# A change to a kernel

A Trainium2 kernel in raw Bass. Each change is traced through the code before it is run; then its result is given, and at the end why.

## The inputs

From the reference program:

~~~python
D_MODEL = 1024
BATCH = 1
SEQ = 512
DEPTH = 2
N_A = DEPTH // 2
N_B = DEPTH - N_A
N_VRES = max(N_A - 1, 0)
HEAD_DIM = 64
N_HEADS = D_MODEL // HEAD_DIM
D_FF = 4 * D_MODEL
DECAY_LORA = 64
AAA_LORA = 64
MV_LORA = 32
GATE_LORA = 160
Q_BLOCK = 128
N_MOD = 6
NORM_EPS = 1e-6
GN_EPS = 64e-5
L2_EPS = 1e-12
CTX_LEN = 256
GRID_W = 64
N_MIXERS = 2
EXPAND = 2
D_INNER = EXPAND * D_MODEL
MLSTM_HEADS = 4
MLSTM_HEAD_DIM = D_INNER // MLSTM_HEADS
CHUNK = 64
CONV_K = 3
FOURIER_GROUPS = 8
FOURIER_GROUP_DIM = D_INNER // FOURIER_GROUPS
N_MLSTM_LAYERS = (DEPTH + 1) // 2
N_FOURIER_LAYERS = DEPTH // 2
LAST_MLSTM = ((DEPTH - 1) // N_MIXERS) * N_MIXERS
EPS = 1e-6
H = MLSTM_HEADS
DH = MLSTM_HEAD_DIM
_drawn_inputs = setup_inputs
def setup_inputs(seed=0):
    out = dict(first_inputs(seed))
    for name, value in second_inputs(seed + 1).items():
        if name != "x":
            out[name + "_2"] = value
    return out
def setup_inputs(seed=0):
    import zlib
    import numpy as np
    out = dict(_drawn_inputs(seed))
    spreads = {}
    factors = {'rw_w1': 8.0,
     'rw_w2': 8.0,
     'rw_kk': 3.925,
     'rw_ka': 3.745,
     'rw_lnw': 4.175,
     'rw_lnb': 6.234,
     'kv_norm_g': 8.0,
     'kv_mod_b': 8.0,
     'kv_kg': 8.0,
     'fx_qg': 8.0,
     'm_conv_b_2': 2.97,
     'm_b_i_2': 8.0}
    for name, (base, spread) in spreads.items():
        noise = np.random.default_rng([zlib.crc32(name.encode()), seed]).standard_normal(out[name].shape)
        drawn = base * np.exp(spread * noise) if base else spread * noise
        out[name] = __import__('jax').numpy.asarray(drawn.astype(out[name].dtype))
    for name, factor in factors.items():
        out[name] = (out[name] * factor).astype(out[name].dtype)
    return out
~~~

## The kernel

This version passes the check below. Parts that the changes do not touch are left out, as marked.

~~~python
from contextlib import ExitStack
import numpy as np
import concourse.bass as bass
from concourse import mybir
F32 = mybir.dt.float32
F32R = mybir.dt.float32r
ACT = mybir.ActivationFunctionType
ALU = mybir.AluOpType
AX = mybir.AxisListType
ds = bass.ds
P = 128
T = 512
D = 1024
KT = D // P
# ... lines 15 to 19 left out
CH = 64
# ... lines 21 to 28 left out
NORM_EPS, GN_EPS = 1e-6, 64e-5
# ... lines 30 to 32 left out
def blocks(w, width=256, kt=8):
# ... lines 34 to 37 left out
    out = np.zeros((b.shape[0], P, BLK), w.dtype)
    out[:, :, :kt * width] = b
    return out
def padded(w, rows, n):
    out = np.zeros((rows, n), np.asarray(w).dtype)
    out[:w.shape[0], :w.shape[1]] = w
    return out
def stream(x):
# ... lines 46 to 50 left out
    lora_w, lora_a = np.zeros((1, P, BLK), np.float32), np.zeros((1, P, BLK), np.float32)
    lora_w[0, :64, :D] = x["rw_w2"][0]
    lora_a[0, 64:, :D] = x["rw_a2"][0]
    a1 = np.zeros((D, P), np.float32)
# ... lines 55 to 75 left out
    made = [("made", f"qk{h}", np.zeros((1, P, BLK), np.float32)) for h in range(4)]
# ... lines 77 to 85 left out
def head_weights(x):
    wif = np.asarray(x["m_w_if_2"][0])
    gate = np.zeros((4, P, 12, GW), wif.dtype)
# ... lines 89 to 101 left out
def vectors(x):
# ... lines 103 to 120 left out
    bias = np.zeros((P, 1), np.float32)
    for d in range(2):
        bias[64 * d:64 * d + 4, 0] = x["m_b_i_2"][0, d]
        bias[64 * d + 32:64 * d + 36, 0] = x["m_b_f_2"][0, d]
    v["bif"] = bias
# ... lines 126 to 128 left out
def constants():
    c = {}
    i = np.arange(P)
# ... lines 132 to 137 stand in the diff
    c["eye"] = i[:, None] % CH == t[None]
    c["centre"] = np.eye(P) - same / 64
    c["keep"] = np.tile(np.arange(T) % CH != 0, (P, 1))
# ... lines 141 to 145 left out
    c["lows"] = np.where(i[:, None] % 32 < 16, 0.0, -1.0)
    gate_row = 64 * (t[None, :16] // 8) + 32 * (t[None, :16] // 4 % 2) + t[None, :16] % 4
    c["gates"] = np.zeros((P, P))
# ... lines 149 to 156 stand in the diff
    return {k: np.asarray(v, np.float32) for k, v in c.items()}
def folded_channels():
    order = [np.concatenate([np.arange(P), [P], np.arange(2 * P - 1, P, -1)]) + 2 * P * g for g in range(ET // 2)]
# ... lines 160 to 172 left out
def layout(x):
    seq = stream(x)
    vec, con = vectors(x), constants()
    ch, tok = dft_tables()
    query, key, qk_gates, value_gates = head_weights(x)
    arrays = {
        "wst": np.concatenate([b for kind, _, b in seq if kind == "split"]),
        "wqt": query, "wkt": key, "gqk": qk_gates, "gv": value_gates,
        "vec": np.concatenate(list(vec.values()), 1),
        "con": np.concatenate(list(con.values()), 1),
        "xT": np.ascontiguousarray(np.asarray(x["x"])[0].T.reshape(KT, P, T).transpose(1, 0, 2)),
# ... lines 184 to 191 left out
    vat, cat = {}, {}
    for table, parts in ((vat, vec), (cat, con)):
        at = 0
# ... lines 195 to 197 left out
    return arrays, plan, vat, cat
# ... lines 199 to 204 left out
class Engine:
# ... lines 206 to 212 left out
    def up16(self, sem):
        self.made[sem] = self.made.get(sem, 0) + 16
        self.latest = sem
        return sem, 16
# ... lines 217 to 220 left out
    def last(self):
        return self.latest, self.book.base.get(self.latest, 0) + self.made[self.latest]
    def need(self, sem, k=1):
# ... lines 224 to 236 left out
        def at(start, step, i):
            return {s: start.get(s, 0) + (i * step[s] if step[s] else 0) for s in step}
# ... lines 239 to 243 left out
class Signal:
    def __init__(self, label, handle):
        self.label, self.handle, self.base, self.made = label, handle, 0, 0
    def inc(self):
        self.made += 1
        return self.handle, 1
    def dma(self):
        self.made += 16
        return self.handle, 16
    def at(self, n):
        return self.handle, self.base + n
# ... lines 255 to 259 left out
    def sem(self, name):
        if name not in self.sems:
            self.sems[name] = self.ctx.enter_context(self.nc.semaphore(name))
        return self.sems[name]
# ... lines 264 to 284 left out
def program(nc, A, out, plan, vat, cat):
    ctx = ExitStack()
    with ctx:
        book = Book(nc, ctx)
        PE, AC, VE, GP, SP = book.engines
        sem = book.sem
        signal = book.flag
        def fixed(name, shape, dt=F32):
# ... lines 293 to 299 left out
        vec = fixed("vec_sb", [P, A["vec"].shape[1]])
        con = fixed("con_sb", [P, A["con"].shape[1]])
        started = fixed("started", [P, len(LAGGED)])
        mod = [fixed(f"mod{i}", [P, 48]) for i in range(2)]
# ... lines 304 to 306 left out
        coef = fixed("coef", [P, 8, KT])
# ... lines 308 to 316 left out
        def tiles(name, at, n=None, dt=F32, shape=None):
            shape = shape or [P, n, T]
            words = int(np.prod(shape[1:]))
            assert at * T + words <= NT * T, (name, at, words, NT)
            if name not in named:
                named[name] = nc.alloc_sbuf_tensor_at(name, shape, dt, offset=off0 + at * 2048)
            return named[name]
        ps = ctx.enter_context(nc.psum_tensor("ps", [P, 8, 512], F32))
        def V(name, i=None, n=1):
            at, width = vat[name]
            return vec[:, at:at + width] if i is None else vec[:, at + i:at + i + n]
        def C(name):
            at, width = cat[name]
            return con[:, at:at + width]
        ident, ones, head = C("ident"), C("ones"), C("head")
        raws = [kind for kind, _, n in plan for _ in range(n)]
        source, firsts, at = [], {}, {"split": 0, "made": 0}
# ... lines 334 to 347 left out
        def load_weights(sp, upto):
            upto = min(upto, len(raws))
            while sent["dma"] < upto:
                r = sent["dma"]
                if r < RAW:
                    sp.dma_start(wraw[:, r], A["wst"][r]).then_inc(w_full[r], 16)
                    sent["dma"] += 1
                    continue
                if raws[r] == "made":
                    sp.wait_ge(qk_stored, 64 * (source[r] + 1))
                    sp.wait_ge(w_split, r - RAW + 1)
                    sp.dma_start(wraw[:, r % RAW], d_qk[source[r]]).then_inc(w_full[r % RAW], 16)
                    sent["dma"] += 1
                    continue
                n = 1
                while r + n < upto and raws[r + n] == "split":
                    n += 1
                turns, c0, w0 = n // 2, r - RAW + 1, source[r]
                def one(k, i):
                    sp.wait_ge(w_split, c0 + k + 2 * i)
                    sp.dma_start(wraw[:, (r + k) % RAW], A["wst"][ds(w0 + k + 2 * i, 1)].rearrange(
                        "a p c -> (a p) c")).then_inc(w_full[(r + k) % RAW], 16)
                if turns > 1:
                    with sp.Fori(0, turns) as i:
                        one(0, i)
                        one(1, i)
                    rest = range(2 * turns, n)
                else:
                    rest = range(n)
                for k in rest:
                    one(k, 0)
                sent["dma"] += n
# ... lines 380 to 382 left out
        def in_quarters(pool, q, s, f, quarter_high, quarter_split):
            for n in range(4):
                c = slice(n * BLK // 4, (n + 1) * BLK // 4)
                made, count = (quarter_high, n + 1) if n < 3 else (sem("w_high"), q + 1)
                pool.tensor_tensor(whi[:, s, c], wraw[:, f, c], C("zero").broadcast_to([P, BLK // 4]), ALU.add).then_inc(made, 1)
# ... lines 388 to 411 left out
                        o = pool.tensor_tensor(whi[:, s, c], wraw[:, f, c], C("zero").broadcast_to([P, width]), ALU.add)
# ... lines 413 to 535 left out
        sq = tiles("sq", 28, 4)
        stat = fixed("stat", [P, 2, 4])
        def square(e, k, src, squared, summed, ring=None):
            if k >= 4:
                e.wait_ge(*summed.at(k - 3))
            e.activation((sq if ring is None else ring)[:, k % 4], src, ACT.Square).then_inc(*squared.inc())
        def square_sum(e, k, squared, summed, ring=None, to=7, n=4):
            e.wait_ge(*squared.at(k + 1))
            for t in range(n):
                o = e.matmul(ps[:, to, t:t + 1], (sq if ring is None else ring)[:, k % 4, P * t:P * t + P], ones[:, 0:1],
                             start=k == 0 and t == 0, stop=k == KT - 1, skip_group_check=True)
            o.then_inc(*summed.inc())
        def root(e, rooted, at=7):
            e.activation(stat[:, 0], ps[:, at, :4], ACT.Sqrt, bias=C("epsn"), scale=1.0 / D).then_inc(*rooted.inc())
        def inverse_root(e, rooted, inverted):
            e.wait_ge(*rooted.at(1))
            e.reciprocal(stat[:, 1], stat[:, 0]).then_inc(*inverted.inc())
        def spread_root(e, inverted, spread):
            e.wait_ge(*inverted.at(1))
            for t in range(4):
                o = e.matmul(ps[:, 7, P * t:P * t + P], stat[:, 1, t:t + 1].broadcast_to([P, P]), ident,
                             start=True, stop=True)
            o.then_inc(*spread.inc())
        def norm_of_x(gain, shift, fresh=True):
            rooted, inverted, spread = signal("rooted"), signal("inverted"), signal("root_spread")
            scaled, rounded, parted = signal("x_scaled"), signal("x_rounded"), signal("x_parted")
            def on_pe(e):
                if fresh:
                    spread_root(e, inverted, spread)
            def on_act(e, beside=None):
                if fresh:
                    root(e, rooted)
                if beside is not None:
                    beside()
                for k in range(KT):
                    e.wait_ge(*scaled.at(k + 1))
                    e.activation(hh[:, k], ps[:, 4 + k % 3], ACT.Identity, bias=shift(k)).then_inc(*rounded.inc())
            def on_dve(e):
                if fresh:
                    inverse_root(e, rooted, inverted)
                    e.wait_ge(*spread.at(1))
                for k in range(KT + 1):
                    if k < KT:
                        if k >= 3:
                            e.wait_ge(*parted.at(k - 2))
                        e.scalar_tensor_tensor(ps[:, 4 + k % 3], x_sb[:, k], gain(k), ps[:, 7], ALU.mult,
                                               ALU.mult).then_inc(*scaled.inc())
                    if k:
                        e.wait_ge(*rounded.at(k))
                        e.scalar_tensor_tensor(hl[:, k - 1], ps[:, 4 + (k - 1) % 3], shift(k - 1),
                                               hh[:, k - 1].bitcast(F32), ALU.add, ALU.subtract).then_inc(*parted.inc())
            return on_pe, on_act, on_dve, lambda k: [parted.at(k + 1)]
        def gains(e, j, g, scale):
            e.scalar_tensor_tensor(coef[:, j], scale, 1.0, g, ALU.add, ALU.mult).then_inc(*VE.up(sem("dve")))
# ... lines 590 to 593 left out
        def load_query(e, u):
            e.dma_start(query_w[:, u % 2].rearrange("p k c -> p (k c)"), A["wqt"][u]).then_inc(query_in[u % 2], 16)
        def load_key(e, h):
            e.dma_start(key_w.rearrange("p k t -> p (k t)"), A["wkt"][h]).then_inc(key_in, 16)
            e.dma_start(qk_gate_w[:].rearrange("p a k c -> p (a k c)"), A["gqk"][h]).then_inc(qk_gate_in, 16)
# ... lines 599 to 621 left out
        def fold_turn(pe, u, bank_):
            return pe.matmul(ps[:, bank_, P:P + GW], fold_rows[:], C("stack"), start=True, stop=True)
        def qk_read_out(act, u, bank_):
            h, m = u // 4, u % 4
            if m == 0:
                act.wait_ge(qk_gate_in, 16 * (h + 1))
                act.activation(qk_gate_w[:, 1], qk_gate_w[:, 1], ACT.Copy, scale=KS).then_inc(gate_scaled, 1)
# ... lines 629 to 654 left out
                act.wait_ge(fold_read, u + 2)
                act.dma_start(d_fold[h], fold_out[:].rearrange("p m c -> p (m c)")).then_inc(fold_stored, 16)
        x_sb = tiles("x", 0, KT)
# ... lines 658 to 700 stand in the diff
                chain = sem("dve")
                dve.memset(hpad[:, :, 0:1], 0.0).then_inc(*VE.up(chain))
                dve.wait_ge(*row_ready.at(1))
                for n in range(8):
                    dve.wait_ge(*first_in[n].at(16))
# ... lines 706 to 715 stand in the diff
        hid, hidh, hidl = tiles("hid", 0, 1), tiles("hidh", 2, 1, F32R), tiles("hidl", 3, 1, F32R)
        hidg, ksq = tiles("hidg", 0, 2), tiles("ksq", 0, 2)
        sgh, sgl = tiles("sgh", 4, 2, F32R), tiles("sgl", 6, 2, F32R)
# ... lines 719 to 725 left out
                      for n, at in (("a", 17), ("b", 33), ("c", 57)))
        rwkv_inputs = ("wr", "w1a1", "g1", "w2", "wk", "a2", "wv")
        MIX_ORDER = (0, 1, 4, 5, 2, 3)
# ... lines 729 to 735 stand in the diff
            kk_squared, kk_summed = signal("kk_squared"), signal("kk_summed")
            kk_rooted, kk_inverted, kk_spread = signal("kk_rooted"), signal("kk_inverted"), signal("kk_spread")
            gain_made, keys_made, scanned = signal("gain_made"), signal("keys_made"), signal("scanned")
            decays, decayed, step = signal("decays_made"), signal("tile_decayed"), signal("own_step")
            small = signal("small_tables")
# ... lines 741 to 743 left out
            def kkw(k):
                return V("pair", 5 * k)
# ... lines 746 to 751 left out
            def _(sp):
                load_key(sp, 0)
# ... lines 754 to 759 stand in the diff
            @block.tensor
            def _(pe):
                def full(name, n, width, j, after=lambda i: None):
                    buf, first = mix_to[j], KT * MIX_ORDER.index(j)
                    for i in range(n):
                        if i == 0 and width == 256:
                            block_by_tile(pe, firsts[name][1], buf[0], buf[1], lambda k: [mix_ready.at(first + k + 1)])
                        else:
                            block_of(pe, firsts[name][1] + i, 0, buf[0], buf[1], KT, width,
                                     tile_ready=(lambda k: mix_ready.at(first + k + 1)) if i == 0 else None)
                        after(i)
# ... lines 771 to 776 stand in the diff
                        pe.matmul(ps[b:b + GW, 7], C("slide")[:, c:c + GW], ksq[:, k % 2], start=k < 4,
                                  stop=k >= 4).then_inc(*kk_summed.inc())
                def spread(g):
# ... lines 780 to 785 left out
                full("wr", 4, 256, 0)
# ... lines 787 to 790 left out
                full("g1", 1, 256, 5)
# ... lines 792 to 797 left out
                full("wk", 4, 256, 2, lambda i: kk_sums(2 * i - 2, 2 * i - 1) if i else None)
# ... lines 799 to 801 left out
                for n in range(KT):
# ... lines 803 to 805 left out
                    if n == 0:
                        spread(0)
                    if n + 1 < KT:
# ... lines 809 to 817 stand in the diff
                    if n >= 2:
                        dve.wait_ge(*mix_ready.at(n - 1))
                    dve.scalar_tensor_tensor(ps[:, 5 + n % 2], hpad[:, k, :T], V(f"mu{j}", k), ps[:, 3 + n % 2],
# ... lines 821 to 841 left out
                def scan(g):
                    dve.wait_ge(*read_done(12 + g))
                    dve.tensor_tensor_scan(cum[:, g], C("keep"), cum[:, g], 0.0, ALU.mult, ALU.add).then_inc(*scanned.inc())
                def inverse_lengths():
# ... lines 846 to 852 left out
                    dve.scalar_tensor_tensor(kk_rows[:], kk_rows[:].bitcast(F32), C("lows"), kk_len[:], ALU.mult,
                                             ALU.add).then_inc(*kk_inverted.inc())
                def decay(g):
# ... lines 856 to 862 left out
                    else:
                        dve.wait_ge(*small.at(4))
# ... lines 865 to 874 left out
                    stepped(dve.tensor_tensor(chunked(rx), chunked(rx), at, ALU.mult))
                    dve.wait_ge(*step.at(n))
# ... lines 877 to 892 stand in the diff
                dve.tensor_scalar(one_ka, V("pair")[:, 1::5], -1.0, 1.0, ALU.mult, ALU.add).then_inc(*small.inc())
                mixing_all(1, 0)
# ... lines 895 to 897 left out
                    rr = slice(64 * n, 64 * n + 64)
                    hidden_low(n, hid[rr, 0], hidl[rr, 0], hidh[rr, 0])
# ... lines 900 to 905 stand in the diff
                for b in range(2):
                    dve.memset(ep[:, b, :, 0:1], 1.0).then_inc(*small.inc())
                inverse_lengths()
                for g in range(KT):
                    decay(g)
            @block.scalar
# ... lines 912 to 923 stand in the diff
                def round_mix():
                    n = highs[0]
# ... lines 926 to 928 left out
                def high(n):
                    for _ in range(n):
                        if parts_made[0] < len(mixes):
                            keep()
                        round_mix()
                def read_out(dst, func, bias=0.0, rows=slice(0, P)):
                    b = bank()
                    act.wait_ge(*AC.need(acc_ready))
                    act.activation(dst, ps[rows, b], func, bias=bias).then_inc(*AC.up(acc_free[b]))
                def hidden(x, func, hi, rows=slice(0, P)):
                    read_out(x, func, rows=rows)
                    act.wait_ge(*AC.last())
# ... lines 941 to 944 left out
                def pair_of(g):
                    if g >= 2:
                        act.wait_ge(*kk_spread.at(g - 1))
                    two = C("bands")[:, 2 * g:2 * g + 2].rearrange("p (h c) -> p h c", c=1).broadcast_to([P, 2, CH])
                    act.activation(kk_pairs[:, g % 2].rearrange("p (h c) -> p h c", h=2), two, ACT.Copy).then_inc(*kk_paired.inc())
                def decays_of(g):
                    if g:
                        act.wait_ge(*keys_made.at(g))
                    act.activation(ps[:, 4], a_sb[:, g], ACT.Identity, bias=one_ka[:, g:g + 1],
                                   scale=V("pair", 5 * g + 1)).then_inc(*gain_made.inc())
                    if g == 0:
                        act.wait_ge(*small.at(2))
                    act.wait_ge(*scanned.at(g + 1))
                    if g >= 2:
                        act.wait_ge(*decayed.at(2 * (g - 1)))
                    c = cum[:, g].rearrange("p (c t) -> p c t", t=CH)
# ... lines 961 to 976 stand in the diff
                high(4)
                hidden_half(0, ACT.Tanh)
                high(4)
                hidden_half(1, ACT.Copy)
                act.wait_ge(*hid_ready.at(2))
                for n in range(2):
                    high(3)
                    hidden(hidg[:, n], ACT.Sigmoid, sgh[:, n])
                high(2)
                def root_lengths():
                    act.wait_ge(*kk_summed.at(KT))
                    act.activation(kk_len[:], ps[:, 7], ACT.Sqrt).then_inc(*kk_rooted.inc())
                for g in range(KT):
                    read_out(cum[:, g], ACT.Sigmoid, V("w0", g))
                    if g == 3:
# ... lines 992 to 997 stand in the diff
                    read_out(k_sb[:, k], ACT.Copy)
                    act.wait_ge(*AC.last())
                    if k >= 2:
                        act.wait_ge(*kk_summed.at(k - 1))
                    act.activation(ksq[:, k % 2], k_sb[:, k], ACT.Square, scale=kkw(k)).then_inc(*kk_squared.inc())
                for g in range(KT):
                    read_out(a_sb[:, g], ACT.Sigmoid, V("a0", g))
                    if g == 2:
                        root_lengths()
                act.wait_ge(*AC.last())
                decays_of(0)
                decays_of(1)
                for g in range(KT):
                    act.wait_ge(*decays.at(2 * g + 2))
                    read_out(v_sb[:, g], ACT.Copy)
                    if g + 2 < KT:
                        pair_of(g + 2)
# ... lines 1015 to 1048 left out
        def s_units(*pairs):
            return [(("SP", p), "v") for p in pairs]
# ... lines 1051 to 1072 left out
        before = {name: order[i - 7][0] for i, (name, _) in enumerate(order) if i >= 7}
        for p in (5, 6, 7):
            before["SP", p] = "SP", p - 3
            unit_bank["SP", p] = unit_bank["SP", p - 3]
        def linear(e, name, xhi, xlo, part=(0, None), nk=8, width=256, **kw):
# ... lines 1078 to 1084 left out
            def two(f, i):
                for j in range(2):
                    block_of(f, q + j, 2 * i, xhi, xlo, nk, width, **kw)
            PE.loop(e, (hi - lo) // 2, two)
        def one_of(buf, i):
            return buf[:, ds(i, 1)].rearrange("p a t -> p (a t)")
        def add_to_x(e, gate, n=KT):
            def four(f, i):
                for j in range(4):
                    b = bank()
                    f.wait_ge(*VE.need(acc_ready))
                    xt = one_of(x_sb, 4 * i + j)
# ... lines 1097 to 1099 left out
        def add_to_x_once(e, gate, squared, added, spare):
            for m in range(KT):
                b = bank()
                e.wait_ge(*VE.need(acc_ready))
                e.scalar_tensor_tensor(x_sb[:, m], ps[:, b], gate(m), x_sb[:, m], ALU.mult,
# ... lines 1105 to 1113 left out
        def squares_of_x(e, squared, added, spare, beside=None):
            for k in range(KT):
# ... lines 1116 to 1122 left out
                e.activation(square_at(k, spare), x_sb[:, k], ACT.Square).then_inc(*squared.inc())
        def add_square(e, k, squared, added, spare):
            if not 0 < k < KT - 1:
                return
            e.wait_ge(*squared.at(k + 1))
# ... lines 1128 to 1135 left out
        def summed_blocks(e, block, squared, added, summed, beside=None):
# ... lines 1137 to 1142 left out
            e.wait_ge(*squared.at(KT))
            sum_of(e, sq_last, 0, False, True).then_inc(*summed.inc())
        yg = tiles("yg", 24, 2)
        phase_start()
        with nc.Block() as block:
# ... lines 1148 to 1152 left out
            inverted, inv_out, inv_in = signal("blocks_inverted"), signal("inverse_out"), signal("inverse_in")
# ... lines 1154 to 1159 left out
            squared, added, summed = signal("x_squared"), signal("square_added"), signal("square_summed")
            row_in, row_ready = signal("cond_row_in"), signal("cond_row_ready")
# ... lines 1162 to 1164 left out
            def load_cond(e, n):
                if n >= 8:
                    e.wait_ge(*cond_used.at(n - 7))
                e.dma_start(cond_w[n % 8][:].rearrange("p m k -> p (m k)"),
                            A["wcond"][MOD0 + 8 + n]).then_inc(*cond_in[n % 8].dma())
            def project_sync(sp):
# ... lines 1171 to 1175 left out
                sp.wait_ge(*by_dve.at(nth["SP", 3][1]))
                sp.dma_start(row[:], A["crow"][0]).then_inc(*row_in.dma())
                sp.wait_ge(*by_dve.at(nth["SP", 7][1]))
# ... lines 1179 to 1183 left out
            def gate_tile(pe, n):
                pe.wait_ge(*by_dve.at(nth["SP" if n < 2 else "Y", n if n < 2 else 4 + n][1]))
                block_of(pe, firsts["g2"][1], 0, sgh, sgl, 2, D, m0=n, mn=1, tell=n == 0)
            def project_tensor(pe):
                block_of(pe, firsts["g2"][1], 0, sgh, sgl, 2, D, m0=4, mn=4, tell=False)
                pe.wait_ge(*by_dve.at(nth["SP", 7][1]))
# ... lines 1190 to 1201 left out
            def project_scalar(act):
                for k in range(KT):
                    act.wait_ge(*AC.need(acc_free[k % NACC]))
                    act.activation(hh[:, k], yg[:, k % 2], ACT.Copy).then_inc(*AC.up(sem("rounded")))
                    if k == 5:
                        act.wait_ge(*row_in.at(16))
                        act.wait_ge(*by_dve.at(nth["SP", 7][1]))
                        act.activation(row_at, row[:], ACT.Silu).then_inc(*row_ready.inc())
                qk_read_out(act, 7, 6)
                act.dma_start(x_sb[:], A["xT"]).then_inc(*AC.up16(sem("x_again")))
# ... lines 1212 to 1216 left out
            def project_vector(dve, finish):
                chain = sem("dve")
                def cond_block(n):
                    if n == 0:
                        dve.wait_ge(*row_ready.at(1))
# ... lines 1222 to 1227 left out
                for k in range(KT + 1):
                    if k < KT:
# ... lines 1230 to 1233 left out
                        dve.wait_ge(*by_dve.at(nth["SP", k][1]))
# ... lines 1235 to 1245 left out
                dve.scalar_tensor_tensor(gate, gate, 1.0, V("modb0", 16, 8), ALU.add, ALU.add).then_inc(*VE.up(chain))
                dve.wait_ge(*VE.last())
                dve.wait_ge(*VE.need(sem("x_again"), 16))
                for m in range(KT):
# ... lines 1250 to 1257 left out
                    if m == 4:
                        dve.wait_ge(*cond_used.at(12))
                        dve.tensor_tensor(mod[0][:, 24:40], mod[0][:, 24:40], V("modb0", 24, 16), ALU.add).then_inc(*VE.up(chain))
                        dve.wait_ge(*VE.last())
# ... lines 1262 to 1265 left out
            def _(sp):
                def bonus_out(d):
                    sp.wait_ge(*by_dve.at(nth["BS", 2 * d + 1][1]))
                    sp.dma_start(d_vb[:, 2 * d:2 * d + 2], arena[:, 65 + 2 * d:67 + 2 * d]).then_inc(*vb_out[d].dma())
                def blocks_out(hf):
                    sp.wait_ge(*by_dve.at(nth["GB", 4 * hf + 3, 1][1]))
                    src = arena[:, A_t(4 * hf):A_t(4 * hf) + 4].rearrange("p a (i t) -> p (a i) t", t=CH)
                    for q in range(4):
                        dst = d_blk[hf, 32 * q:32 * q + 32].rearrange("i (s t) -> s i t", t=32)
                        sp.dma_start(dst, src[32 * q:32 * q + 32, :, 32 * (q % 2):32 * (q % 2) + 32]).then_inc(*blk_out.dma())
                def blocks_in(hf):
                    sp.wait_ge(*blk_out.at(64 * (hf + 1)))
                    sp.dma_start(tt.rearrange("p s t -> p (s t)"), d_blk[hf]).then_inc(*blk_in.dma())
                def inverse_back(hf):
                    sp.wait_ge(*inverted.at(hf + 1))
                    sp.dma_start(d_inv[hf], tt.rearrange("p s t -> p (s t)")).then_inc(*inv_out.dma())
                    sp.dma_start(d_turn[hf], tn.rearrange("p s t -> p (s t)")).then_inc(*inv_out.dma())
# ... lines 1283 to 1286 left out
                    for q in range(4):
                        src = d_inv[hf, 32 * q:32 * q + 32].rearrange("i (s t) -> s i t", t=32)
                        sp.dma_start(dst[32 * q:32 * q + 32, :, 32 * (q % 2):32 * (q % 2) + 32], src).then_inc(*inv_in.dma())
                    for q in (0, 2):
                        src = d_turn[hf, 32 * q:32 * q + 32].rearrange("i (s t) -> s i t", t=32)
                        sp.dma_start(t11[hf][32 * q:32 * q + 32].rearrange("p (i t) -> p i t", t=32),
                                     src).then_inc(*inv_in.dma())
# ... lines 1294 to 1305 left out
                sp.dma_start(arena[:, 25:33], d_vb).then_inc(*vb_in.dma())
# ... lines 1307 to 1311 left out
            def _(pool):
# ... lines 1313 to 1315 left out
                for hf in HALVES:
# ... lines 1317 to 1325 left out
                    pool.tensor_copy(tn, tt.rearrange("p s t -> p t s")).then_inc(*inverted.inc())
# ... lines 1327 to 1559 left out
            def _(act):
# ... lines 1561 to 1607 left out
                def y_squares(hf):
                    for p in range(4 * hf, 4 * hf + 4):
# ... lines 1610 to 1612 left out
                        act.activation(ysq[:, p % 2], arena[:, YV_t(p)], ACT.Square).then_inc(*y_squared.inc())
                    act.wait_ge(*y_summed.at(4 * hf + 4))
                    act.activation(ylen, ps[:, 7, P * hf:P * hf + P], ACT.Sqrt, bias=C("epsg"),
                                   scale=1.0 / 64).then_inc(*y_rooted.inc())
                def y_pairs():
                    act.wait_ge(*vb_out[3].at(16))
                    for p in range(KT):
                        two = C("heads")[:, 2 * p:2 * p + 2].rearrange("p (h c) -> p h c", c=1).broadcast_to([P, 2, CH])
                        act.activation(ypairs[:, p].rearrange("p (h c) -> p h c", h=2), two, ACT.Copy).then_inc(*y_paired.inc())
# ... lines 1622 to 1730 left out
                        taken(dve.scalar_tensor_tensor(r_sb[:, p], ps[:, unit_bank["SP", p]], V("pair", 5 * p + 4),
                                                       arena[:, 25 + p], ALU.add, ALU.add))
# ... lines 1733 to 1775 left out
        def mlp_phase(layer, gain_no, context=False):
# ... lines 1777 to 1779 left out
            with nc.Block() as block:
                norm_pe, norm_act, norm_dve, normed = norm_of_x(lambda k: coef[:, gain_no, k:k + 1],
                                                                lambda k: mod[layer][:, 24 + k:25 + k])
                squared, added, summed = signal("x_squared"), signal("square_added"), signal("square_summed")
# ... lines 1784 to 1788 left out
                row_in, row_ready = signal("cond_row_in"), signal("cond_row_ready")
# ... lines 1790 to 1793 left out
                def load_cond(act, n):
                    if n >= 2:
                        act.wait_ge(*cond_used.at(n - 1))
                    act.dma_start(cond_w[n % 2][:].rearrange("p m k -> p (m k)"),
                                  A["wcond"][cond_from[layer][n]]).then_inc(*cond_in[n % 2].dma())
# ... lines 1799 to 2085 left out
        with nc.Block() as block:
# ... lines 2087 to 2091 left out
            squared, summed = [signal("q_squared"), signal("k_squared")], [signal("q_summed"), signal("k_summed")]
            rooted, inverted, root_high = signal("qk_rooted"), signal("qk_inverted"), signal("root_high")
# ... lines 2094 to 2096 left out
            inverse, spread = signal("sum_inverse"), signal("sum_spread")
            x_squared, x_added, x_summed = signal("x_squared"), signal("square_added"), signal("square_summed")
# ... lines 2099 to 2114 left out
            def _(pe):
# ... lines 2116 to 2127 left out
                def scale(i, j):
                    if i >= 2:
                        pe.wait_ge(*(gated if j else weighted).at(i - 1))
                    elif i:
                        pe.wait_ge(*pair_normed.at(j + 1))
                    pe.matmul(ps[:, VALUES if j else SPREAD], pair_rows[:, i], rms_split[:, j], start=True,
                              stop=True).then_inc(*gain_spread.inc())
# ... lines 2135 to 2215 left out
            def _(act):
# ... lines 2217 to 2226 left out
                def root_of(j):
                    act.wait_ge(*summed[j].at(2))
                    act.activation(lengths[j][:], ps[:, 5 + j], ACT.Sqrt, bias=C("epsn"),
                                   scale=1.0 / 64).then_inc(*rooted.inc())
# ... lines 2231 to 2406 left out
        with nc.Block() as block:
# ... lines 2408 to 2415 left out
            rooted, inverted = signal("rooted"), signal("inverted")
# ... lines 2417 to 2419 left out
            scaled, rounded, parted = signal("h_scaled"), signal("h_rounded"), signal("h_parted")
# ... lines 2421 to 2463 left out
            def _(pe):
# ... lines 2465 to 2490 left out
                def passes(to, j, m, k, part, begins):
                    wh, wl = (w[:, (first + j) % SPL].rearrange("p (k c) -> p k c", k=KT)[:, k, P * m:P * m + P] for w in (whi, wlo))
                    for n, (w, x) in enumerate(((wh, h2h), (wh, h2l), (wl, h2h))):
                        o = pe.matmul(to, w, x[:, k, part], start=begins and n == 0, stop=k == KT - 1 and n == 2,
                                      skip_group_check=True)
# ... lines 2496 to 2573 left out
            def _(act):
# ... lines 2575 to 2595 left out
                def value_read(h, n):
# ... lines 2597 to 2601 left out
                    act.activation(vsb[:, n], ps[:, b], ACT.Identity, bias=vsum[:, n:n + 1],
                                   scale=512.0).then_inc(*AC.up(acc_taken))
# ... lines 2604 to 2607 left out
                def round_h(n):
                    src, gain, norm, shift, k, part, width = h_of(n)
# ... lines 2610 to 2673 left out
            def _(dve):
                def scale_h(n):
                    src, gain, norm, shift, k, part, width = h_of(n)
# ... lines 2677 to 2680 left out
                def part_h(n):
                    src, gain, norm, shift, k, part, width = h_of(n)
# ... lines 2683 to 2826 left out
        def wide_out(e, name, y_low, squared, added, summed, kept=None):
# ... lines 2828 to 2846 left out
        with nc.Block() as block:
# ... lines 2848 to 2852 left out
            x_back, squared = signal("x_back"), signal("x_squared")
            kept_spread, x_final = signal("kept_root_spread"), signal("x_final")
            added, summed = signal("square_added"), signal("square_summed")
# ... lines 2856 to 2892 left out
            def _(pe):
                def spread(i, n):
# ... lines 2895 to 2898 left out
                    pe.matmul(ps[:, 6 + n], one, nmax[rr], start=True, stop=True).then_inc(*PE.up(sem("spread")))
# ... lines 2900 to 3012 left out
            def _(act):
                def spread_taken(n):
                    act.wait_ge(*AC.need(sem("spread")))
# ... lines 3016 to 3091 left out
                def deviation(bank_):
                    act.wait_ge(*AC.need(sem("h_square_used"), 2))
                    act.activation(stat[:, 0], ps[:, bank_, :4], ACT.Sqrt, bias=C("epsn"),
                                   scale=1.0 / 512).then_inc(*AC.up(sem("h_dev")))
# ... lines 3096 to 3277 left out
        with nc.Block() as block:
# ... lines 3279 to 3285 left out
            squared, added, summed = signal("x_squared"), signal("square_added"), signal("square_summed")
# ... lines 3287 to 3465 left out
        with nc.Block() as block:
            rooted, inverted, spread = signal("rooted"), signal("inverted"), signal("root_spread")
# ... lines 3468 to 3487 left out
def kernel(**inputs):
# ... lines 3489 to 3491 left out
    arrays, plan, vat, cat = layout(x)
    nc = bacc.Bacc("TRN2", target_bir_lowering=False, num_devices=1, dynamic_dma_scratch_size=512)
    A = {n: nc.dram_tensor(n, a.shape, F32, kind="ExternalInput").ap() for n, a in arrays.items()}
# ... lines 3495 to 3499 left out
~~~

## The check

Each version is built for the chip and then run in the instruction-level simulator with its race detector on. The run must end, and the outputs must be finite and agree with the reference within bounds. A version can fail by a data race, a semaphore race, a deadlock, NaN or inf, wrong values, a read of memory that it has not written, or a refusal by the build. The simulator fills memory that was never written with NaN and refuses most reads of bytes that still belong to an earlier tile.

## Change 1, to the kernel above

~~~diff
--- before.py
+++ after.py
@@ -132,6 +132,8 @@
     same = i[:, None] // 64 == i[None] // 64
     c["ident"] = np.eye(P)
     c["ones"] = np.ones((P, P))
+    c["epsn"] = np.full((P, 1), NORM_EPS)
+    c["zero"] = np.zeros((P, 1))
     c["head"] = same * 1.0
     t = np.arange(CH)
     c["mrec"] = np.concatenate([i[:, None] % CH < t[None], i[:, None] % CH <= t[None]], 1)
@@ -149,8 +151,6 @@
     for j in range(4):
         c["gates"][GW * j + np.arange(16), gate_row[0]] = 1.0
     c["later"] = np.where(i[:, None] <= i[None], 0.0, -1e30)
-    c["epsn"] = np.full((P, 1), NORM_EPS)
-    c["zero"] = np.zeros((P, 1))
     c["epsg"] = np.full((P, 1), GN_EPS)
     c["stack"] = i[:, None] % GW == np.arange(GW)[None]
     c["half"] = (i[:, None] % 32 == 0) & (i[:, None] // 64 == np.arange(2)[None])
@@ -658,43 +658,66 @@
         hpad = tiles("hpad", 8, shape=[P, KT, T + 1])
         phase_start()
         with nc.Block() as block:
-            squared, summed = signal("x_squared"), signal("square_summed")
+            squared, summed, paired = signal("x_squared"), signal("square_summed"), signal("squares_paired")
             rooted, inverted, spread = signal("rooted"), signal("inverted"), signal("root_spread")
-            row_ready, row_in = signal("cond_row_ready"), signal("cond_row_in")
+            row_ready, row_in, root_laid = signal("cond_row_ready"), signal("cond_row_in"), signal("root_laid")
+            x_normed = signal("x_normed")
+            x_in = [signal(f"x_in{j}") for j in range(4)]
             first_in = [signal(f"first_in{n}") for n in range(8)]
             first_w = [tiles(f"first_w{n}", 33 + 4 * n, shape=[P, 2, D]) for n in range(8)]
             first_row = tiles("first_row", 65, shape=[P, D])
+            root_rows, root_table = tiles("root_rows", 67, shape=[P, T]), tiles("root_table", 68, shape=[P, 1])
             row_at = ps[:, 4:6].rearrange("p b t -> p (b t)")
+            early = cat["zero"][0] + 1
             @block.sync
             def _(sp):
-                sp.dma_start(vec[:], A["vec"]).then_inc(*SP.up16(sem("vec_loaded")))
-                sp.dma_start(con[:], A["con"]).then_inc(*SP.up16(sem("con_loaded")))
+                sp.dma_start(con[:, :early], A["con"][:, :early]).then_inc(*SP.up16(sem("con_loaded")))
                 for n in range(8):
                     sp.dma_start(first_w[n][:].rearrange("p m k -> p (m k)"), A["wcond"][MOD0 + n]).then_inc(*first_in[n].dma())
+                sp.dma_start(vec[:], A["vec"]).then_inc(*SP.up16(sem("vec_loaded")))
+                load_weights(sp, 1)
+                sp.dma_start(con[:, early:], A["con"][:, early:]).then_inc(*SP.up16(sem("con_rest_loaded")))
                 load_weights(sp, RAW)
-                sp.wait_ge(sem("vec_loaded"), 16)
-                sp.wait_ge(sem("con_loaded"), 16)
-                sp.wait_ge(sem("x_loaded"), 16)
             @block.gpsimd
             def _(pool):
                 for k, name in enumerate(LAGGED):
                     pool.memset(started[:, k:k + 1], 0.0).then_inc(*GP.up(sem(name)))
+                for j in range(4):
+                    pool.wait_ge(*squared.at(2 * j + 2))
+                    two = 2 * (j % 2)
+                    pool.tensor_tensor(sq[:, two], sq[:, two], sq[:, two + 1], ALU.add).then_inc(*paired.inc())
+                pool.wait_ge(*root_laid.at(1))
+                for k in range(KT):
+                    pool.tensor_tensor(x_sb[:, k], x_sb[:, k], root_rows[:], ALU.mult).then_inc(*x_normed.inc())
+                pool.wait_ge(*x_normed.at(KT))
             @block.scalar
             def _(act):
                 act.dma_start(first_row[:], A["crow"][0]).then_inc(*row_in.dma())
-                act.dma_start(x_sb[:], A["xT"]).then_inc(*AC.up16(sem("x_loaded")))
+                for j in range(4):
+                    act.dma_start(x_sb[:, 2 * j:2 * j + 2], A["xT"][:, 2 * j:2 * j + 2]).then_inc(*x_in[j].dma())
                 act.wait_ge(*row_in.at(16))
                 act.activation(row_at, first_row[:], ACT.Silu).then_inc(*row_ready.inc())
-                act.wait_ge(sem("x_loaded"), 16)
                 for k in range(KT):
-                    square(act, k, x_sb[:, k], squared, summed)
-                act.wait_ge(*summed.at(KT))
+                    if k % 2 == 0:
+                        act.wait_ge(*x_in[k // 2].at(16))
+                        if k >= 4:
+                            act.wait_ge(*summed.at(k // 2 - 1))
+                    act.activation(sq[:, k % 4], x_sb[:, k], ACT.Square).then_inc(*squared.inc())
+                act.wait_ge(sem("con_loaded"), 16)
+                act.activation(root_table[:], C("zero"), ACT.Sqrt)
+                act.wait_ge(*summed.at(4))
                 root(act, rooted)
+                act.wait_ge(*spread.at(1))
+                act.activation(root_rows[:], ps[:, 7], ACT.Copy).then_inc(*root_laid.inc())
             @block.tensor
             def _(pe):
                 pe.wait_ge(sem("con_loaded"), 16)
-                for k in range(KT):
-                    square_sum(pe, k, squared, summed)
+                for j in range(4):
+                    pe.wait_ge(*paired.at(j + 1))
+                    for t in range(4):
+                        o = pe.matmul(ps[:, 7, t:t + 1], sq[:, 2 * (j % 2), P * t:P * t + P], ones[:, 0:1],
+                                      start=j == 0 and t == 0, stop=j == 3, skip_group_check=True)
+                    o.then_inc(*summed.inc())
                 spread_root(pe, inverted, spread)
             @block.vector
             def _(dve):
@@ -706,10 +729,13 @@
                     for m in range(2):
                         dve.scalar_tensor_tensor(first_w[n][:, m], first_w[n][:, m], 1.0, row_at, ALU.mult, ALU.mult,
                                                  accum_out=mod[0][:, 2 * n + m:2 * n + m + 1]).then_inc(*VE.up(chain))
-                inverse_root(dve, rooted, inverted)
+                        if (n, m) == (3, 0):
+                            inverse_root(dve, rooted, inverted)
                 dve.wait_ge(*VE.last())
                 dve.wait_ge(*VE.need(sem("vec_loaded"), 16))
                 dve.tensor_tensor(mod[0][:, :16], mod[0][:, :16], V("modb0", 0, 16), ALU.add).then_inc(*VE.up(chain))
+                dve.wait_ge(*VE.last())
+                gains(dve, 0, V("nmix0"), mod[0][:, 8:16])
         small_sb = tiles("small_sb", 73, shape=[P, T])
         stay, one_ka = small_sb[:, :6 * KT], small_sb[:, 192:192 + KT]
         kk_pairs = tiles("kk_pairs", 73, shape=[P, T], dt=F32R)[:, 200:456].rearrange("p (s c) -> p s c", s=2)
@@ -729,7 +755,7 @@
         phase_start()
         with nc.Block() as block:
             turn["banks"] = 3
-            scaled, shifted = signal("x_scaled"), signal("x_shifted")
+            shifted_even, shifted_odd = signal("even_x_shifted"), signal("odd_x_shifted")
             own_part, mixed = signal("own_part_made"), signal("mixed")
             mix_high, mix_ready = signal("mix_high"), signal("mix_ready")
             hid_high, hid_ready = signal("hid_high"), signal("hid_ready")
@@ -754,6 +780,7 @@
                 load_query(sp, 0)
                 load_query(sp, 1)
                 load_weights(sp, ahead(*rwkv_inputs)[0] - 1)
+                sp.wait_ge(sem("con_rest_loaded"), 16)
             @block.gpsimd
             def _(pool):
                 split_weights(pool, ahead(*rwkv_inputs)[1] - 1, 4)
@@ -771,6 +798,7 @@
                 def kk_sums(*tiles_):
                     if not tiles_[0]:
                         pe.wait_ge(fold_read, 1)
+                        pe.wait_ge(sem("con_rest_loaded"), 16)
                     pe.wait_ge(*kk_squared.at(tiles_[-1] + 1))
                     for k in tiles_:
                         b, c = GW * (k % 4), 14 - 2 * k
@@ -809,9 +837,9 @@
                         spread(n + 1)
             @block.vector
             def _(dve):
-                def scale(k):
-                    dve.scalar_tensor_tensor(x_sb[:, k], x_sb[:, k], coef[:, 0, k:k + 1], ps[:, 7], ALU.mult,
-                                             ALU.mult).then_inc(*scaled.inc())
+                def shift(k):
+                    dve.tensor_scalar(hpad[:, k, 1:], x_sb[:, k], coef[:, 0, k:k + 1], mod[0][:, k:k + 1], ALU.mult,
+                                      ALU.add).then_inc(*shifted_odd.inc())
                 def mixing(n):
                     j, k = mixes[n]
                     dve.wait_ge(*own_part.at(n + 1))
@@ -877,16 +905,13 @@
                     m = stepped(dve.tensor_tensor(ps[:, 5], ps[:, 5], ax, ALU.mult))
                     dve.wait_ge(*step.at(m))
                     dve.tensor_tensor(ax, ps[:, 5], en[:, g % 2], ALU.mult).then_inc(*decayed.inc())
-                gains(dve, 0, V("nmix0"), mod[0][:, 8:16])
                 mu0 = vat["mu0"][0]
                 dve.tensor_scalar(stay, vec[:, mu0:mu0 + 6 * KT], -1.0, 1.0, ALU.mult, ALU.add).then_inc(*small.inc())
-                dve.wait_ge(*VE.last())
-                for k in range(3):
-                    scale(k)
+                shift(1)
                 for n in range(KT):
                     mixing(n)
-                    if n + 3 < KT:
-                        scale(n + 3)
+                    if n % 2 == 0 and n + 3 < KT:
+                        shift(n + 3)
                     if n:
                         mix_low(n - 1)
                 mix_low(KT - 1)
@@ -900,6 +925,7 @@
                 mixing_all(2, 1)
                 for n in range(2):
                     hidden_low(2 + n, hidg[:, n], sgl[:, n], sgh[:, n])
+                dve.wait_ge(sem("con_rest_loaded"), 16)
                 for g in range(KT):
                     scan(g)
                 mixing_all(3, 3)
@@ -912,12 +938,12 @@
             def _(act):
                 parts_made, highs = [0], [0]
                 def shift(k):
-                    act.wait_ge(*scaled.at(k + 1))
-                    act.activation(hpad[:, k, 1:], x_sb[:, k], ACT.Identity, bias=mod[0][:, k:k + 1]).then_inc(*shifted.inc())
+                    act.activation(hpad[:, k, 1:], x_sb[:, k], ACT.Identity, bias=mod[0][:, k:k + 1],
+                                   scale=coef[:, 0, k:k + 1]).then_inc(*shifted_even.inc())
                 def keep():
                     j, k = mixes[parts_made[0]]
                     if parts_made[0] < KT:
-                        act.wait_ge(*shifted.at(k + 1))
+                        act.wait_ge(*(shifted_odd if k % 2 else shifted_even).at(k // 2 + 1))
                     act.activation(ps[:, 3 + parts_made[0] % 2], hpad[:, k, 1:], ACT.Copy,
                                    scale=stay[:, KT * j + k:KT * j + k + 1]).then_inc(*own_part.inc())
                     parts_made[0] += 1
@@ -961,16 +987,15 @@
                     act.activation(ep[:, g % 2, :, 1:], c, ACT.Exp, scale=-HALF).then_inc(*decays.inc())
                     act.activation(wend[:, NC * g:NC * g + NC], c[:, :, CH - 1], ACT.Exp, scale=-HALF)
                     act.activation(en[:, g % 2], cum[:, g], ACT.Exp, scale=HALF).then_inc(*decays.inc())
-                pair_of(0)
-                pair_of(1)
-                act.wait_ge(*small.at(1))
                 for k in range(KT):
-                    shift(k)
+                    if k % 2 == 0:
+                        shift(k)
+                    if k == 0:
+                        act.wait_ge(*small.at(1))
+                    keep()
                     if k:
-                        keep()
-                    if k >= 2:
                         round_mix()
-                high(2)
+                high(1)
                 for k in range(KT):
                     high(2)
                     read_out(r_sb[:, k], ACT.Copy)
@@ -992,6 +1017,9 @@
                         qk_read_out(act, 0, 7)
                     elif g == 6:
                         fold_read_out(act, 0, 7)
+                act.wait_ge(sem("con_rest_loaded"), 16)
+                pair_of(0)
+                pair_of(1)
                 act.wait_ge(*hid_ready.at(4))
                 for k in range(KT):
                     high(1)
~~~

### Trace

1. Hunks in order.
- `constants`: `epsn` and `zero` move behind `ones`, so `early = cat["zero"][0] + 1` = 128+128+1+1 = 258 columns.
- First block, sync: `con` is loaded in two parts, on `con_loaded` and `con_rest_loaded`; the three closing waits go.
- First block, pool: pair sums in `sq`, then `x_sb` times `root_rows`.
- First block, scalar: `x` in four loads, squares, `root_table`, `root_rows`.
- First block, tensor: four sums in bank 7.
- First block, vector: `inverse_root` moves into the loop, and `gains` moves here.
- Second block: shifts are split between scalar (even) and vector (odd), `keep`/`round_mix` are reordered, `pair_of(0)` and `pair_of(1)` move later, and four waits on `con_rest_loaded` appear on sync, tensor, vector and scalar.

2. Does the `sq` ring overwrite live data? Squares 0 and 1 fill slots 0 and 1. Pool waits `squared.at(2)` and writes slot 0; tensor waits `paired.at(1)`. Square 4 into slot 0 waits `summed.at(1)`, which follows both the pool add and the matmuls. Square 6 into slot 2 waits `summed.at(2)`. At j=3 pool waits `squared.at(8)`. Slot 1 is read only by the pool add that precedes `paired`. The chain of waits covers each reuse.

3. Bank 7: the start flag is set only at j=0, t=0. Columns 1 to 3 find their bits clear and overwrite, and later j accumulate. The Trainium skill's PSUM page gives this behaviour for disjoint columns. `root` waits `summed.at(4)`, `spread_root` waits `inverted`, and the scalar copy waits `spread.at(1)`. Silu writes banks 4 and 5, which vector reads. No collision is visible in bank 7.

4. Could `inverse_root` at (3,0) close a cycle? `rooted` needs the squares, pool sums and matmuls. None waits for a vector loop step, and `row_ready` comes earlier on scalar. The cycle does not exist.

5. Pool's operands `sq`, `x_sb` and `root_rows` are in SBUF, so they are legal. The product waits `root_laid.at(1)`, after all squares have read `x_sb`. New tiles 67 and 68 lie past `first_row` (65 and 66). `root_table` is never read. The last pool wait is `x_normed.at(KT)`.

6. Removed waits: `x_loaded` is replaced by `x_in[j].at(16)`. `vec_loaded` is still met by vector before the block ends. `con_loaded` is met by scalar and tensor. `gains` follows the bias add with `VE.last()` and after the `vec_loaded` wait. Its result crosses the block boundary without its own wait; the old `gains` similarly read `mod[0]` written last in the earlier block. The boundary code is left out, so no fault is claimed there.

7. Is the arithmetic preserved? Pool gives x·r, and the shifts give x·r·coef + mod. The old order was (x·coef·r) + mod. The values match up to rounding. `x_again` reloads `x` later.

8. Shift schedule: vector issues shift 1, mixing 0, shift 3, mixing 1, mixing 2, shift 5, mixing 3, mixing 4, shift 7. Scalar issues keep 0, keep 1, round 0, keep 2, round 1, up to keep 7, round 6. Keep 7 needs `shifted_odd.at(4)`, issued after mixing 4, while round 5 already required mixing 5. Every wait can be met. Bank reuse: keep 2 into bank 3 follows round 0, the same spacing as before. After `high(1)` there are 9 keeps and 8 rounds; before there were 7+2 and 6+2. Even rows wait `shifted_even.at(k//2+1)`, covering the same-engine read. `small.at(1)` precedes keep 0.

9. `load_weights(sp, 1)` then `load_weights(sp, RAW)` sends r=0, then r=1 onward, because `sent["dma"]` persists. Weight splitting reads `C("zero")`, inside the first 258 columns. That use is safe.

10. Every constant past column 258 now lands with a DMA that nobody awaits in the first block. Vector: `C("keep")` in `scan` and `C("lows")` both follow the new wait. Scalar: `C("bands")` in `pair_of` follows its wait, and the moved calls keep their order among the pairs. Tensor: `C("slide")` follows the wait inside `kk_sums`.

11. Tensor has one more: `fold_turn` does `pe.matmul(ps[:, bank_, P:P + GW], fold_rows[:], C("stack"), ...)`. `stack` is defined after `later` and `epsg`, well past column 258. Is this matmul in the second block, and before tensor's wait? Scalar calls `fold_read_out(act, 0, 7)` at g == 6 of the `w0` loop. `kk_sums` first runs with tiles 0 and 1 after `wk` block 1, doing `pe.wait_ge(fold_read, 1)` and only then the `con_rest_loaded` wait. A fold read counted by `fold_read` presupposes that the fold product was already issued on tensor. The call line is in the omitted part; if the turn goes with that product, it likely comes ahead of the wait, and no hunk touches the omitted stretch.

12. Could another engine's wait order it indirectly? Scalar waits for `con_rest_loaded` only after the g loop that holds the fold read. Vector waits just before `scan`. The `w2` read-outs on scalar do not wait for the scans, and the hidden layers feeding `w2` and `g2` were split earlier. Sync's wait is its last line. Later weight DMAs come from the same queue, but the Trainium skill's DMA page says completion is not FIFO per issuing engine. The writer of `fold_rows` is in left-out lines; no printed line gives it a link to the rest of `con`.

13. Weighing: sums, ring, shifts, banks and counts close. What stays open is tensor's read of `C("stack")` against the second `con` load, with the wait possibly placed too late. In simulated time the bytes probably have landed, so values would be right, but the race detector should see an unordered DMA write and matmul read. The forecast is a data race, tempered by the unseen fold lines and block boundary, and by the possibility that an unprinted link orders it.

Verdict before the run: it fails with a data race (chance of passing: 52 in 100).

### Result

The version passed the check. It also gave the right result on a Trainium2 chip.

## Why change 1 passed

A near version failed with a semaphore race:

~~~text
SemaphoreRace: SP (I-80) increments semaphore 146:con_loaded from 16 to 32 and is not ordered after PE (I-138)'s wait for it >= 16, which can be met by SP (I-69) (incremented it to 16) and also by this update: on hardware the wait may pass after either.
~~~

From that version to this one:

~~~diff
--- before.py
+++ after.py
@@ -667,5 +667,5 @@
             first_w = [tiles(f"first_w{n}", 33 + 4 * n, shape=[P, 2, D]) for n in range(8)]
             first_row = tiles("first_row", 65, shape=[P, D])
-            root_rows = tiles("root_rows", 67, shape=[P, T])
+            root_rows, root_table = tiles("root_rows", 67, shape=[P, T]), tiles("root_table", 68, shape=[P, 1])
             row_at = ps[:, 4:6].rearrange("p b t -> p (b t)")
             early = cat["zero"][0] + 1
@@ -677,5 +677,5 @@
                 sp.dma_start(vec[:], A["vec"]).then_inc(*SP.up16(sem("vec_loaded")))
                 load_weights(sp, 1)
-                sp.dma_start(con[:, early:], A["con"][:, early:]).then_inc(*SP.up16(sem("con_loaded")))
+                sp.dma_start(con[:, early:], A["con"][:, early:]).then_inc(*SP.up16(sem("con_rest_loaded")))
                 load_weights(sp, RAW)
             @block.gpsimd
@@ -705,5 +705,5 @@
                     act.activation(sq[:, k % 4], x_sb[:, k], ACT.Square).then_inc(*squared.inc())
                 act.wait_ge(sem("con_loaded"), 16)
-                act.activation(stat[:, 0, 0:1], C("zero"), ACT.Sqrt)
+                act.activation(root_table[:], C("zero"), ACT.Sqrt)
                 act.wait_ge(*summed.at(4))
                 root(act, rooted)
@@ -781,5 +781,5 @@
                 load_query(sp, 1)
                 load_weights(sp, ahead(*rwkv_inputs)[0] - 1)
-                sp.wait_ge(sem("con_loaded"), 32)
+                sp.wait_ge(sem("con_rest_loaded"), 16)
             @block.gpsimd
             def _(pool):
@@ -799,5 +799,5 @@
                     if not tiles_[0]:
                         pe.wait_ge(fold_read, 1)
-                        pe.wait_ge(sem("con_loaded"), 32)
+                        pe.wait_ge(sem("con_rest_loaded"), 16)
                     pe.wait_ge(*kk_squared.at(tiles_[-1] + 1))
                     for k in tiles_:
@@ -926,5 +926,5 @@
                 for n in range(2):
                     hidden_low(2 + n, hidg[:, n], sgl[:, n], sgh[:, n])
-                dve.wait_ge(sem("con_loaded"), 32)
+                dve.wait_ge(sem("con_rest_loaded"), 16)
                 for g in range(KT):
                     scan(g)
@@ -1018,5 +1018,5 @@
                     elif g == 6:
                         fold_read_out(act, 0, 7)
-                act.wait_ge(sem("con_loaded"), 32)
+                act.wait_ge(sem("con_rest_loaded"), 16)
                 pair_of(0)
                 pair_of(1)
~~~

The version splits one load of `con` into two DMAs from the same queue, with only the `x`-independent weights and `vec` loads between them. PE and the scalar engine wait for the first part alone, so the riskiest point is the meaning of `con_loaded` at 16. It holds because the second load signals elsewhere: `.then_inc(*SP.up16(sem("con_rest_loaded")))`. One DMA raises each semaphore, once, to 16. The printed reads of `keep`, `lows`, `bands` and `slide` in the second block follow a wait for `sem("con_rest_loaded"), 16`.

The near version put both loads on `con_loaded` and waited 32 for the rest. Its message names SP (I-80), the 16-to-32 increment, against PE (I-138)'s wait for 16; likely these are the second `con` load and `pe.wait_ge(sem("con_loaded"), 16)` of the first block. Nothing holds the second DMA until that wait has passed or until the first load's increments have arrived. The diff also moves the output of the early `ACT.Sqrt` from `stat` to `root_table`; the message does not concern that line.

The deciding rule is in the message and in the Trainium skill's DMA page: each DMA adds its 16 in pieces from engines that finish independently, so two DMAs in flight on one semaphore can make 16 together while the first has not fully landed. PE would then read `ones` too early. Such a stale read on a chip was not run.

The trace in hindsight. No step visited the place that decides. Step 1 named both semaphores, and step 6 said "`con_loaded` is met by scalar and tensor" without asking how many DMAs raise it. Counting the `up16` calls on each name in the sync block gives one apiece, which is the protection.

Steps 11 to 13 made the finding. Step 11 took `fold_turn`'s read of `C("stack")` to precede the tensor wait, and step 12 turned "no printed line gives it a link" into a race. That was an inference about order, not an access traced from its writer to its reader; the run reported no race there. Which line orders that read is not established by the run. Step 10 rightly placed the reads of `keep`, `lows`, `bands` and `slide` behind the new waits; it did not cover `stack`, which step 11 took up.

The counts hold: 258 early columns, and 9 keeps with 8 rounds both before and after. The trace named no second fault.

To carry over. When one load is split into two DMAs that can be in flight together, count the DMAs that raise each semaphore: a wait for the first part's 16 is sound only if no other unordered DMA adds to it.
